# A change to a kernel

A Trainium2 kernel in raw Bass. Each change is traced through the code before it is run; then its result is given, and at the end why.

## The inputs

From the reference program:

~~~python
D_MODEL = 2048
BATCH = 1
SEQ = 512
DEPTH = 1
HEAD_DIM = 128
MIX_W = D_MODEL
RET_HEADS = (MIX_W // 2) // HEAD_DIM
RET_W = RET_HEADS * HEAD_DIM
RET_CHUNK = 128
DSA_HEADS = (MIX_W // 2) // HEAD_DIM
DSA_KV_HEADS = 2
DSA_W = DSA_HEADS * HEAD_DIM
DSA_KV_W = DSA_KV_HEADS * HEAD_DIM
IDX_HEADS = 16
IDX_DIM = 64
TOPK_MAX = 256
Q_BLOCK = 128
D_FF = 4 * D_MODEL
N_MOD = 6
IN_SPLITS = (RET_W, RET_W, RET_W, RET_W,
             DSA_W, DSA_KV_W, DSA_KV_W,
             IDX_HEADS * IDX_DIM, IDX_DIM, IDX_HEADS)
IN_WIDTH = sum(IN_SPLITS)
EPS = 1e-6
kernel_name = "hybrid_retention_dsa_adaln_block"
_drawn_inputs = setup_inputs
def setup_inputs(seed: int = 0) -> dict:
    key = jax.random.key(seed)
    ks = jax.random.split(key, 16)
    nrm = jax.random.normal
    f32 = jnp.float32
    return {
        "x": nrm(ks[0], (BATCH, SEQ, D_MODEL), f32),
        "c": nrm(ks[1], (BATCH, D_MODEL), f32),
        "w_ada": nrm(ks[2], (DEPTH, D_MODEL, N_MOD * D_MODEL), f32) * (0.5 * D_MODEL ** -0.5),
        "b_ada": nrm(ks[3], (DEPTH, N_MOD * D_MODEL), f32) * 0.01,
        "norm1_g": 1.0 + 0.02 * nrm(ks[4], (DEPTH, D_MODEL), f32),
        "norm2_g": 1.0 + 0.02 * nrm(ks[5], (DEPTH, D_MODEL), f32),
        "w_in": nrm(ks[6], (DEPTH, D_MODEL, IN_WIDTH), f32) * (D_MODEL ** -0.5),
        "ret_beta": 1.0 + 0.02 * nrm(ks[7], (DEPTH, RET_W), f32),
        "q_norm_g": 1.0 + 0.02 * nrm(ks[8], (DEPTH, HEAD_DIM), f32),
        "k_norm_g": 1.0 + 0.02 * nrm(ks[9], (DEPTH, HEAD_DIM), f32),
        "idx_k_norm_g": 1.0 + 0.02 * nrm(ks[10], (DEPTH, IDX_DIM), f32),
        "dsa_beta": 1.0 + 0.02 * nrm(ks[11], (DEPTH, DSA_W), f32),
        "w_out": nrm(ks[12], (DEPTH, MIX_W, D_MODEL), f32) * (MIX_W ** -0.5),
        "w_mlp1": nrm(ks[13], (DEPTH, D_MODEL, D_FF), f32) * (D_MODEL ** -0.5),
        "w_mlp2": nrm(ks[14], (DEPTH, D_FF, D_MODEL), f32) * (D_FF ** -0.5),
    }
def setup_inputs(seed=0):
    import zlib
    import numpy as np
    out = dict(_drawn_inputs(seed))
    spreads = {}
    factors = {'b_ada': 3.281,
     'norm1_g': 8.0,
     'norm2_g': 21.226,
     'ret_beta': 36.558,
     'q_norm_g': 8.0,
     'k_norm_g': 8.0,
     'idx_k_norm_g': 8.0,
     'dsa_beta': 25.912}
    for name, (base, spread) in spreads.items():
        noise = np.random.default_rng([zlib.crc32(name.encode()), seed]).standard_normal(out[name].shape)
        drawn = base * np.exp(spread * noise) if base else spread * noise
        out[name] = __import__('jax').numpy.asarray(drawn.astype(out[name].dtype))
    for name, factor in factors.items():
        out[name] = (out[name] * factor).astype(out[name].dtype)
    return out
~~~

## The kernel

This version passes the check below. Parts that the changes do not touch are left out, as marked.

~~~python
import math
import numpy as np
import concourse.bass as bass
from concourse import mybir
F32 = mybir.dt.float32
F32R = mybir.dt.float32r
ALU = mybir.AluOpType
ACT = mybir.ActivationFunctionType
AX = mybir.AxisListType
P = 128
L = 512
D = 2048
NB = L // P
KT = D // P
FF = 4 * D
HEADS = 8
KV = 2
PER_KV = HEADS // KV
HW = HEADS * P
IDX_HEADS, IDX_DIM = 16, 64
TOPK = L // 4
EPS = 1e-6
DROP = -3.0e38
TAKEN = -3.4e38
COL_RQ, COL_RK, COL_RV, COL_RG = 0, HW, 2 * HW, 3 * HW
COL_DQ = 4 * HW
COL_DK = COL_DQ + HW
COL_IQ = COL_DK + 2 * KV * P
COL_IK = COL_IQ + IDX_HEADS * IDX_DIM
SMALL = IDX_DIM + IDX_HEADS
HI, LO = 0, 1
PASSES = ((HI, HI), (HI, LO), (LO, HI))
V_C, V_N1, V_N2, V_RB, V_DB, V_QG, V_KG, V_IG, V_ROWS = 0, 16, 32, 48, 56, 64, 65, 66, 67
C_ID, C_CAUSAL, C_NEG, C_ONES, C_COS, C_SIN, C_QDEC, C_KDEC, C_END = (
    0, 128, 256, 384, 512, 768, 1024, 1056, 1088)
U_SMALL, U_IQ, U_LOOP, PER_G = 4, 5, 7, 10
IQ_EARLY = 3
EARLY = 4 * P + IQ_EARLY * P
LATE = P + SMALL
IQ_ORDER = (0, 1, 2, 7, 3, 4, 5, 6)
Q_SMALL, Q_IQ = 4 * U_SMALL, 4 * U_IQ
U_WO = U_LOOP + KV * PER_G
U_MLP = U_WO + 8
PER_C = 8
STEPS = FF // 1024
# ... lines 46 to 59 stand in the diff
        return
    eng.wait_ge(sem, value)
class Steps:
    def __init__(self, eng, sem):
        self.eng, self.sem, self.n = eng, sem, 0
    def step(self, ins):
        ins.then_inc(self.sem, 1)
        self.n += 1
    def link(self, ins):
        self.step(ins)
        self.eng.wait_ge(self.sem, self.n)
    def wait(self):
        self.eng.wait_ge(self.sem, self.n)
def build(nc, x, vecs, b_ada, consts, w_ada, w_in, w_out, w_mlp1, w_mlp2, out):
    base = 16512
    def at(name, offset, shape, dt=F32):
        return nc.alloc_sbuf_tensor_at(name, shape, dt, offset=base + offset)
    h = at("h", 0, [P, KT, 2, L], F32R)
    raw = at("raw", 65536, [P, 2, 4096])
    w_hi = at("w_hi", 98304, [P, 4, 1024], F32R)
    w_lo = at("w_lo", 114688, [P, 4, 1024], F32R)
    XR = 131072
    resid = at("resid", XR, [P, KT, L])
    iqT = at("iqT", XR, [P, 8, L])
    y_raw = at("y_raw", XR, [P, HEADS, L])
    kT = at("kT", XR + 16384, [P, KV, L])
    v_nat = at("v_nat", XR + 20480, [P, NB, KV * P])
    qT = at("qT", XR + 24576, [P, PER_KV, L])
    RB = XR + 32768
    con = at("con", RB, [P, C_END])
    cursor = [RB + 4 * C_END]
    def small(name, *shape):
        t = at(name, cursor[0], [P, *shape])
        cursor[0] += -(-4 * math.prod(shape) // 32) * 32
        return t
    bias_cols = small("bias_cols", 6 * KT)
    vec = small("vec", V_ROWS + 1)
    mod = small("mod", 6 * KT)
    gain = small("gain", 2, KT)
    csilu = small("csilu", 2, KT)
    half = small("half", 8)
    mx = small("mx", 8)
    sums = small("sums", 8)
    ms = small("ms", 16)
    m8 = small("m8", 8)
    bn6 = small("bn6", NB, 6)
    bn2 = small("bn2", NB, 2)
    w_idx = small("w_idx", NB, IDX_HEADS)
    RC = RB + 4352 + 2048
    acc = at("acc", RC, [P, 2, L])
    ada = at("ada", RC + 4096, [P, 2, 1024])
    score = at("score", RC + 12288, [P, 1280])
    pT = at("pT", RC + 12288, [P, 1280])
    masks = at("masks", RC + 17408, [P, 1280])
    nat = at("nat", RC + 22528, [P, NB, L])
    prob = at("prob", RC + 22528, [P, 1280])
    k_nat = at("k_nat", RC + 22528, [P, NB, KV * P])
    ik_nat = at("ik_nat", RC + 26624, [P, NB, IDX_DIM])
    ik2 = at("ik2", RC + 27648, [P, NB, 2, IDX_DIM])
    ikT = at("ikT", RC + 30720, [P, L])
    v_cur = at("v_cur", RC + 32768, [P, NB, P])
    rstd1 = at("rstd1", RC + 32768, [P, L])
    x_junk = at("x_junk", RC + 12288, [P, D])
    rows = at("rows", RC + 20480, [P, 2, P])
    rot = at("rot", RC + 34816, [P, 2, 256])
    junk = at("junk", RC + 34816, [P, L])
    stage = at("stage", RC + 36864, [P, 2, L])
    tmp1 = at("tmp1", RC + 36864, [P, 2, L])
    diag1 = at("diag1", RC + 36864, [P, NB, P])
    x_nat = at("x_nat", 65536 + 16384, [P, 2, D])
    first = [at("ada_first0", 12 * 4096, [P, 2048]), at("ada_first1", 14 * 4096, [P, 2048]),
             at("ada_first2", RC + 4096, [P, 2048]), at("ada_first3", RC + 22528, [P, 2048])]
    ret = at("ret", RC, [P, 3, 4, NB, P])
    qkT = at("qkT", RC + 24576, [P, 2, L])
    innerT = at("innerT", RC + 28672, [P, L])
    state = at("state", RC + 30720, [P, 3, P])
# ... lines 136 to 162 left out
    rows_turned, rows_taken = sem("rows_turned"), sem("rows_taken")
    half_set, silu_exp, silu_ready = sem("half_set"), sem("silu_exp"), sem("silu_ready")
    x_turned, x_taken = sem("x_turned"), sem("x_taken")
    x_squared = sem("x_squared")
    diag_ready, rstd_spread = sem("diag_ready"), sem("rstd_spread")
    ms_ready, rstd_ready = sem("ms_ready"), sem("rstd_ready")
    scale_used, shift_used = sem("scale_used"), sem("shift_used")
    ada_scaled = sem("ada_scaled")
    ada_used = [sem("ada_used_vector"), sem("ada_used_gpsimd")]
    mod_summed, mod_taken = sem("mod_summed"), sem("mod_taken")
    t_ready, h_hi, h_ready = sem("t_ready"), sem("h_hi"), sem("h_ready")
    ik_ready, ik_turned, ikT_ready = sem("ik_ready"), sem("ik_turned"), sem("ikT_ready")
    k_ready, k_turned, kT_ready = sem("k_ready"), sem("k_turned"), sem("kT_ready")
    iq_ready, idx_done, idx_taken = sem("iq_ready"), sem("idx_done"), sem("idx_taken")
    idx_added = sem("idx_added")
    q_ready, q_turned, qT_ready = sem("q_ready"), sem("q_turned"), sem("qT_ready")
    rg_exp, stage_ready = sem("rg_exp"), sem("stage_ready")
    logits_done, logits_ready = sem("logits_done"), sem("logits_ready")
    exp_done, p_ready, p_turned, pT_ready = sem("exp_done"), sem("p_ready"), sem("p_turned"), sem("pT_ready")
    pv_done, y_ready = sem("pv_done"), sem("y_ready")
    yd_hi, yd_ready = sem("yd_hi"), sem("yd_ready")
    qk_turned, qkT_ready = sem("qk_turned"), sem("qkT_ready")
    state_done, state_ready = sem("state_done"), sem("state_ready")
    inner_done, inner_ready = sem("inner_done"), sem("inner_ready")
    o_done, z_ready, z_turned = sem("o_done"), sem("z_ready"), sem("z_turned")
    yr_hi, yr_ready = sem("yr_hi"), sem("yr_ready")
    added = sem("added")
    ss_ready, ss_summed = sem("ss_ready"), sem("ss_summed")
    t2_ready, h2_hi, h2_ready = sem("t2_ready"), sem("h2_hi"), sem("h2_ready")
    relu_done, sq_ready, mid_hi, mid_ready = sem("relu_done"), sem("sq_ready"), sem("mid_hi"), sem("mid_ready")
    out_turned, out_ready = sem("out_turned"), sem("out_ready")
    dve_step, pool_step = sem("dve_step"), sem("pool_step")
    w_in_v = w_in.rearrange("(k p) n -> p k n", p=P)
    w_out_v = w_out.rearrange("(k p) n -> p k n", p=P)
    w1_v = w_mlp1.rearrange("(k p) n -> p k n", p=P)
    w2_v = w_mlp2.rearrange("(k p) n -> p k n", p=P)
    ada_v = w_ada.rearrange("(k p) n -> p k n", p=P)
    def unit_source(u):
        if u < U_SMALL:
            return w_in_v[:, 4 * u:4 * u + 4, COL_DK:COL_DK + EARLY]
        if u == U_SMALL:
            return w_in_v[:, :, COL_IK - P:COL_IK + SMALL]
        if u < U_LOOP:
            k, col = 8 * (u - U_IQ), COL_IQ + IQ_EARLY * P
        elif u < U_WO:
            g, m = divmod(u - U_LOOP, PER_G)
            first_col = {GR_DQ: COL_DQ, GR_RG: COL_RG, GR_RQ: COL_RQ, GR_RK: COL_RK, GR_RV: COL_RV}[m // 2]
            k, col = 8 * (m % 2), first_col + 512 * g
        else:
            half_, v = divmod(u - U_WO, 4)
            return w_out_v[:, 8 * (1 - half_):8 * (2 - half_), 512 * v:512 * v + 512]
        return w_in_v[:, k:k + 8, col:col + 512]
    def is_tiles(u):
        return U_IQ <= u < U_LOOP or u >= U_WO
    def raw_chunk(u, j):
        slot = raw[:, u % 2, :]
        if u <= U_SMALL:
            width = 4 * LATE if u == U_SMALL else EARLY
            return slot[:, width * j:width * j + width]
        if is_tiles(u):
            return slot.rearrange("p (k n) -> p k n", k=8)[:, :, P * j:P * j + P]
        return slot[:, 1024 * j:1024 * j + 1024]
    def split_chunk(w, u, j):
        if u <= U_SMALL:
            return w[:, j, 0:4 * LATE if u == U_SMALL else EARLY]
        if is_tiles(u):
            return w[:, j, :].rearrange("p (k n) -> p k n", k=8)
        return w[:, j, :]
    def span(i):
        return P * (i + 1)
    MASK_AT = [0, 128, 384, 768]
    SCORE_AT = [0, 0, 256, 640]
    LOGIT_AT = [(0, 0), (1, 0), (0, 128), (2, 0)]
    TURN_AT = [(0, 0), (1, 0), (2, 0), (1, 384)]
    PT_AT = [0, 512, 896, 1152]
    TURN_ORDER = (0, 1, 3, 2)
# ... lines 239 to 252 stand in the diff
        def _(sp):
            def ada_piece(n, k):
                piece, col = 4 * n + k, 2 * D + 512 * n
                if piece == 0:
                    sp.wait_ge(scale_used, 16)
                for used in ada_used:
                    need(sp, used, piece)
                sp.dma_start(ada[:].rearrange("p e (k n) -> p (e k) n", k=2),
                             ada_v[:, 4 * k:4 * k + 4, col:col + 512]).then_inc(ada_landed, 16)
            def store(g, gr, tb):
                use = 12 * g + 4 * (gr - 1) + tb
                sp.wait_ge(stage_ready, use + 1)
                sp.dma_start(ret_dram[gr - 1, P * tb:P * tb + P, 512 * g:512 * g + 512],
                             stage[:, use % 2, :]).then_inc(ret_stored[use % 2], 16)
            def store_v(g):
                sp.wait_ge(v_taken, 4 * g + 4)
                sp.dma_start(ret_dram[3, :, 512 * g:512 * g + 512].rearrange("(b p) n -> p b n", p=P),
                             nat[:]).then_inc(v_stored, 16)
            def load_head(k):
                g = k // 4
                if k < 3:
                    sp.wait_ge(y_ready, HEADS)
                    sp.wait_ge(mod_taken, 8 + ADA_ACCS)
                else:
                    sp.wait_ge(z_ready, k - 2)
                for s in range(2):
                    sp.wait_ge(ret_stored[s], 96 * (g + 1))
                sp.wait_ge(v_stored, 16 * (g + 1))
                for kind in range(4):
                    sp.dma_start(ret[:, k % 3, kind], ret_dram[kind, :, P * k:P * k + P]
                                 .rearrange("(b p) d -> p b d", p=P)).then_inc(ret_landed[k % 3], 16)
            def slot(q):
                if Q_LOOP <= q < Q_WO:
                    g, r = divmod(q - Q_LOOP, PER_GQ)
                    if 16 <= r < 20:
                        store(g, GR_RG, r - 16)
                    if r in (23, 31):
                        for tb in range(NB):
                            store(g, GR_RQ if r == 23 else GR_RK, tb)
                    if r == 39:
                        store_v(g)
                for n, k in ada_pieces_at(q + 1):
                    ada_piece(n, k)
            def after_unit(u):
                if u == U_WO - 1:
                    for k in range(3):
                        load_head(k)
                    sp.wait_ge(yd_ready, HEADS)
                    sp.wait_ge(xT_stored, 16)
                    sp.dma_start(resid[:], xT_dram).then_inc(resid_landed, 16)
                for k in {U_WO: (3,), U_WO + 1: (4, 5), U_WO + 2: (6, 7)}.get(u, ()):
                    load_head(k)
            def load_unit(u):
                need(sp, lo_done, 4 * (u - 1))
                rows, width = (4, EARLY) if u < U_SMALL else (KT, LATE) if u == U_SMALL else (8, 512)
                dst = raw[:, u % 2, 0:rows * width].rearrange("p (k n) -> p k n", k=rows)
                sp.dma_start(dst, unit_source(u)).then_inc(raw_landed[u % 2], 16)
            def first_piece(cc, t):
                s, sec = divmod(t, 2)
                need(sp, shift_used if sec else scale_used, 4 * cc + s - 1)
                col = D * (1 - sec) + 512 * cc
                sp.dma_start(first[t % 4][:].rearrange("p (k n) -> p k n", k=4),
                             ada_v[:, 4 * s:4 * s + 4, col:col + 512]).then_inc(first_landed[t % 4], 16)
            sp.dma_start(con[:], consts).then_inc(const_landed, 16)
            for s in range(2):
                sp.dma_start(x_nat[:, s, :], x[P * s:P * s + P, :]).then_inc(x_landed[s], 16)
            for t in range(4):
                first_piece(0, t)
            for s in range(2):
                sp.wait_ge(x_turned, 4 * s + 4)
                sp.wait_ge(x_squared, s + 1)
                sp.dma_start(x_nat[:, s, :], x[P * (s + 2):P * (s + 3), :]).then_inc(x_landed[s], 16)
            for t in range(4, 8):
                first_piece(0, t)
            load_unit(0)
            for cc in range(1, 4):
# ... lines 329 to 341 left out
                    slot(q)
                after_unit(u - 2)
            with sp.Fori(0, STEPS) as c:
                for m in range(PER_C):
                    u = U_MLP + m
                    sp.wait_ge(lo_done, 4 * (u - 1) + 4 * PER_C * c)
                    if m < 4:
                        a, hf = divmod(m, 2)
                        src = w1_v[:, 8 * hf:8 * hf + 8, bass.ds(1024 * c + 512 * a, 512)]
                    else:
                        src = w2_v[:, bass.ds(8 * c, 8), 512 * (m - 4):512 * (m - 3)]
                    sp.dma_start(raw[:, u % 2, :].rearrange("p (k n) -> p k n", k=8),
                                 src).then_inc(raw_landed[u % 2], 16)
        @block.scalar
        def _(act):
            def split_hi(u, j, trip=0):
                need(act, chunk_used, 4 * (u - 1) + j + 1 + 4 * PER_C * trip)
                if j == 0:
                    act.wait_ge(raw_landed[u % 2], 16 * (u // 2 + 1) + 16 * (PER_C // 2) * trip)
                act.activation(split_chunk(w_hi, u, j), raw_chunk(u, j), ACT.Copy).then_inc(hi_done, 1)
            def h_high(kt):
                act.wait_ge(t_ready, kt + 1)
                act.activation(h[:, kt, HI, :], tmp1[:, kt % 2, :], ACT.Identity,
                               bias=mod[:, kt:kt + 1]).then_inc(h_hi, 1)
            def softmax_exp(hd):
                act.wait_ge(logits_ready, hd + 1)
                for i in range(NB):
                    at_ = MASK_AT[i]
                    act.activation(prob[:, at_:at_ + span(i)], prob[:, at_:at_ + span(i)], ACT.Exp,
                                   bias=mx[:, 4 + i:5 + i], accum_out=sums[:, i:i + 1]).then_inc(exp_done, 1)
            def take_pT(hd):
                for kb in TURN_ORDER:
                    (bank, col), width = TURN_AT[kb], L - P * kb
                    act.wait_ge(p_turned, 3 * hd + bank + 1)
                    act.activation(pT[:, PT_AT[kb]:PT_AT[kb] + width], pa[:, bank, col:col + width],
                                   ACT.Copy).then_inc(pT_ready, 1)
            def take_iq(tile, place, bank, q):
                act.wait_ge(chunk_used, q + 1)
                if place == 0:
                    act.wait_ge(xT_stored, 16)
                    act.wait_ge(h_ready, KT)
                act.activation(iqT[:, tile, :], bank, ACT.Copy).then_inc(iq_ready, 1)
            def take_group(g, group, done):
                for tb in range(NB):
                    if tb < 3:
                        act.wait_ge(proj_done, 3 * (1 + group + 5 * g) + tb + 1)
                    else:
                        act.wait_ge(chunk_used, Q_LOOP + PER_GQ * g + 8 * group + 8)
                    if tb == 0 and group == 0:
                        need(act, v_stored, 16 * g)
                        act.wait_ge(ik_turned, 1)
                    if tb == 0 and group == 1:
                        act.wait_ge(q_turned, 4 * g + 4)
                    if tb == 0 and group == 4:
                        act.wait_ge(p_turned, 12 * g + 12)
                    act.activation(nat[:, tb, :], pj[:, tb, :], ACT.Copy).then_inc(done, 1)
            def before_split(q):
                if Q_LOOP <= q < Q_WO:
                    g, r = divmod(q - Q_LOOP, PER_GQ)
                    if r in (7, 15):
                        take_group(g, r // 8, proj_free)
                    if r == 39:
                        take_group(g, 4, v_taken)
            def scale_ada(n, k):
                act.wait_ge(ada_landed, 16 * (4 * n + k + 1))
                for i in range(2):
                    tile = ada[:, 1, 512 * i:512 * i + 512]
                    act.activation(tile, tile, ACT.Copy,
                                   scale=csilu[:, 0, 4 * k + 2 + i:4 * k + 3 + i]).then_inc(ada_scaled, 1)
            def gate_exp(g, tb):
                use = 12 * g + tb
                act.wait_ge(proj_free, 12 + 16 * g + tb + 1)
                need(act, ret_stored[use % 2], 16 * (use // 2))
                act.activation(stage[:, use % 2, :], nat[:, tb, :], ACT.Exp, scale=-1.0).then_inc(rg_exp, 1)
            def index_relu(n):
                i, hh = ITEMS[n]
                act.wait_ge(idx_done, n + 1)
                need(act, idx_added, n - 1)
                act.activation(stage[:, n % 2, 0:span(i)], pa[:, n % 4, 0:span(i)], ACT.Relu).then_inc(idx_taken, 1)
            def slot(q):
                for n, k in ada_pieces_at(q):
                    scale_ada(n, k)
                if q == Q_SMALL - 1:
                    for t in range(IQ_EARLY):
                        take_iq(t, t, pa[:, t, :], q)
                if q == Q_IQ - 1:
                    take_iq(IQ_ORDER[3], 3, pa[:, 3, :], q)
                if Q_IQ + 4 <= q < Q_LOOP:
                    j = q - Q_IQ - 4
                    take_iq(IQ_ORDER[4 + j], 4 + j, pj[:, j, :], q)
                for n in items_at(q):
                    index_relu(n)
                if Q_LOOP <= q < Q_WO:
                    g, r = divmod(q - Q_LOOP, PER_GQ)
                    for tb in {15: (0, 1), 17: (2,), 18: (3,)}.get(r, ()):
                        gate_exp(g, tb)
                    if r in LOGITS_AT:
                        softmax_exp(4 * g + LOGITS_AT.index(r))
                    if r in TURNS_AT:
                        take_pT(4 * g + TURNS_AT.index(r))
                if q == Q_WO - 1:
                    act.wait_ge(chunk_used, Q_WO)
                    act.wait_ge(y_ready, HEADS)
                    for t in range(HEADS):
                        act.activation(h[:, 8 + t, HI, :], y_raw[:, t, :], ACT.Copy).then_inc(yd_hi, 1)
                if Q_WO <= q < Q_WO + 16 and q % 2 == 0:
                    for b in range(2):
                        act.wait_ge(qk_turned, q - Q_WO + b + 1)
                        act.activation(qkT[:, b, :], pa[:, b, :], ACT.Copy).then_inc(qkT_ready, 1)
                if Q_WO + 3 <= q < Q_WO + 16 and q % 2:
                    retention_hi((q - Q_WO - 3) // 2)
                if q == Q_WO + 15:
                    retention_hi(7)
            def retention_hi(k):
                act.wait_ge(z_turned, k + 1)
                act.activation(h[:, k, HI, :], pa[:, 0, :], ACT.Copy,
                               scale=vec[:, V_RB + k:V_RB + k + 1]).then_inc(yr_hi, 1)
            act.dma_start(rows[0:96, 0, :], b_ada).then_inc(rows_landed, 16)
            act.dma_start(rows[0:V_ROWS, 1, :], vecs).then_inc(rows_landed, 16)
            act.wait_ge(rows_taken, 2)
            act.activation(csilu[:, 1, :], vec[:, V_C:V_C + KT], ACT.Exp, scale=-1.0).then_inc(silu_exp, 1)
            for tb in range(NB):
                act.wait_ge(x_landed[tb % 2], 16 * (tb // 2 + 1))
                need(act, x_squared, tb)
                act.activation(x_junk[:], x_nat[:, tb % 2, :], ACT.Square,
                               accum_out=ms[:, tb:tb + 1]).then_inc(x_squared, 1)
                for q in range(4):
                    act.wait_ge(x_turned, 4 * tb + q + 1)
                    act.activation(resid[:, 4 * q:4 * q + 4, P * tb:P * tb + P],
                                   pj[:, q, :].rearrange("p (k t) -> p k t", k=4), ACT.Copy).then_inc(x_taken, 1)
            for q in range(4):
                split_hi(0, q)
            for cc in range(4):
                for m in range(4):
                    h_high(4 * cc + m)
                for q in range(4 * cc + 4, 4 * cc + 8):
                    split_hi(q // 4, q % 4)
                    slot(q - 4)
            for q in range(20, Q_MLP):
                before_split(q - 4)
                split_hi(q // 4, q % 4)
                slot(q - 4)
            for j in range(4):
                split_hi(U_MLP, j)
            for kt in range(KT):
                act.wait_ge(t2_ready, kt + 1)
                act.activation(h[:, kt, HI, :], relu[:, kt % 2, :], ACT.Identity,
                               bias=mod[:, 48 + kt:49 + kt]).then_inc(h2_hi, 1)
            def relu_tile(n, c):
                a, j = divmod(n, 4)
                act.wait_ge(chunk_used, 4 * (U_MLP + 2 * a + 1) + j + 1 + 32 * c)
                if isinstance(c, int) and c == 0 and n < 2:
                    act.wait_ge(h2_ready, KT)
                else:
                    act.wait_ge(sq_ready, 8 * c + n - 1)
                act.activation(relu[:, n % 2, :], (pa if a else pj)[:, j, :], ACT.Relu).then_inc(relu_done, 1)
            def mid_high(n, c):
                act.wait_ge(sq_ready, 8 * c + n + 1)
                act.activation(mid[:, n, HI, :], sq[:, n % 2, :], ACT.Copy).then_inc(mid_hi, 1)
            def output(t):
                act.wait_ge(out_turned, t + 1)
                need(act, out_stored[t % 2], 16 * (t // 2))
                act.activation(out_nat[:, t % 2, :], (pa if t // 4 % 2 else pj)[:, t % 4, :],
                               ACT.Copy).then_inc(out_ready, 1)
                act.wait_ge(out_ready, t + 1)
                act.dma_start(out[:, P * t:P * t + P].rearrange("(b p) d -> p b d", p=P),
                              out_nat[:, t % 2, :].rearrange("p (b d) -> p b d", b=NB)).then_inc(out_stored[t % 2], 16)
            def mlp_step(c, from_chunk, last=False):
                for qn in range(from_chunk, 32):
                    split_hi(U_MLP + qn // 4, qn % 4, c)
                    if 8 <= qn < 12 or 16 <= qn < 20:
                        n = qn - 8 if qn < 12 else qn - 12
                        relu_tile(n, c)
                        if n > 0:
                            mid_high(n - 1, c)
                        if n == 7:
                            mid_high(n, c)
                    if last and qn > 20:
                        output(qn - 21)
# ... lines 521 to 530 left out
        def _(pool):
# ... lines 532 to 560 left out
            def slot(q):
                for n, k in ada_pieces_at(q):
# ... lines 563 to 587 left out
        def _(dve):
# ... lines 589 to 722 left out
            def index_item(n):
                i, hh = ITEMS[n]
# ... lines 725 to 758 left out
                use = 12 * g + tb
                s_ = stage[:, use % 2, :]
                dve.wait_ge(rg_exp, 4 * g + tb + 1)
                own.link(dve.tensor_scalar(s_, s_, 1.0, None, ALU.add))
                own.link(dve.reciprocal(s_, s_))
                dve.tensor_tensor(s_, s_, nat[:, tb, :], ALU.mult).then_inc(stage_ready, 1)
            def take_rotated(g, gr):
                dec = C_QDEC if gr == GR_RQ else C_KDEC
                for tb in range(NB):
                    use = 12 * g + 4 * (gr - 1) + tb
                    x3 = pj[:, tb, :].rearrange("p (h d two) -> p h d two", h=4, two=2)
                    s3 = stage[:, use % 2, :].rearrange("p (h d two) -> p h d two", h=4, two=2)
                    cos = con[:, C_COS + 64 * tb:C_COS + 64 * tb + 64].unsqueeze(1).to_broadcast([P, 4, 64])
                    sin = con[:, C_SIN + 64 * tb:C_SIN + 64 * tb + 64].unsqueeze(1).to_broadcast([P, 4, 64])
                    r0 = rot[:, 0, :].rearrange("p (h d) -> p h d", h=4)
                    r1 = rot[:, 1, :].rearrange("p (h d) -> p h d", h=4)
                    bank_ready(U_LOOP + PER_G * g + 2 * gr + 1, 1 + gr + 5 * g, tb)
                    own.step(dve.tensor_tensor(r0, x3[:, :, :, 0], cos, ALU.mult))
                    own.link(dve.tensor_tensor(r1, x3[:, :, :, 1], sin, ALU.mult))
                    need(dve, ret_stored[use % 2], 16 * (use // 2))
                    own.step(dve.tensor_tensor(s3[:, :, :, 0], r0, r1, ALU.subtract))
                    own.wait()
                    own.step(dve.tensor_tensor(r0, x3[:, :, :, 0], sin, ALU.mult))
                    dve.tensor_tensor(r1, x3[:, :, :, 1], cos, ALU.mult).then_inc(proj_free, 1)
                    own.wait()
                    dve.wait_ge(proj_free, 8 + 16 * g + 4 * gr + tb + 1)
                    own.link(dve.tensor_tensor(s3[:, :, :, 1], r0, r1, ALU.add))
                    sh = stage[:, use % 2, :].rearrange("p (h d) -> p h d", h=4)
                    d_ = con[:, dec + 8 * tb + 4 * g:dec + 8 * tb + 4 * g + 4].unsqueeze(2).to_broadcast([P, 4, P])
                    dve.tensor_tensor(sh, sh, d_, ALU.mult).then_inc(stage_ready, 1)
            def masked_logits(hd):
                for i in (0, 2, 1, 3):
                    bank, col = LOGIT_AT[i]
                    dve.wait_ge(logits_done, 3 * hd + bank + 1)
                    own.step(dve.tensor_tensor_reduce(
                        prob[:, MASK_AT[i]:MASK_AT[i] + span(i)], pa[:, bank, col:col + span(i)],
                        masks[:, MASK_AT[i]:MASK_AT[i] + span(i)], 1.0, -3.0e38, ALU.add, ALU.max, mx[:, i:i + 1]))
                own.wait()
                dve.tensor_scalar(mx[:, 4:8], mx[:, 0:4], -1.0, None, ALU.mult).then_inc(logits_ready, 1)
            def normalise(hd):
                dve.wait_ge(exp_done, 4 * hd + 4)
                own.link(dve.reciprocal(sums[:, 4:8], sums[:, 0:4]))
                for i in range(NB):
                    p_i = prob[:, MASK_AT[i]:MASK_AT[i] + span(i)]
                    dve.tensor_scalar(p_i, p_i, sums[:, 4 + i:5 + i], None, ALU.mult).then_inc(p_ready, 1)
            def take_y(hd):
                dve.wait_ge(pv_done, hd + 1)
                dve.tensor_scalar(y_raw[:, hd, :], pa[:, 3, :], vec[:, V_DB + hd:V_DB + hd + 1], None,
                                  ALU.mult).then_inc(y_ready, 1)
            def later_piece(n, k):
                piece = 4 * n + k
                dve.wait_ge(ada_landed, 16 * (piece + 1))
                if k > 0:
                    dve.wait_ge(ada_used[0], piece)
                for i in range(2):
                    src, c_col = ada[:, 0, 512 * i:512 * i + 512], csilu[:, 0, 4 * k + i:4 * k + i + 1]
                    if k == 0 and i == 0:
                        own.link(dve.tensor_scalar(acc[:, 0, :], src, c_col, None, ALU.mult))
                    elif i == 0:
                        own.link(dve.scalar_tensor_tensor(acc[:, 0, :], src, c_col, acc[:, 0, :], ALU.mult, ALU.add))
                    else:
                        dve.scalar_tensor_tensor(acc[:, 0, :], src, c_col, acc[:, 0, :], ALU.mult,
                                                 ALU.add).then_inc(ada_used[0], 1)
            rounds_done = 0
            for q in range(Q_WO):
                for n in ada_sum_at(q - 1):
                    take_mod(n)
                if q == Q_SMALL - 1:
                    take_kv()
                if q == Q_SMALL + 1:
                    scale_k()
                if q == Q_SMALL + 2:
                    take_kT()
                if q == Q_IQ - 1:
                    take_small()
                if q == Q_IQ + 1:
                    scale_small()
                if q == Q_IQ + 2:
                    take_ikT()
                for n in items_at(q):
                    index_item(n)
                if q >= Q_LOOP:
                    g, r = divmod(q - Q_LOOP, PER_GQ)
                    if r == 7:
                        square_q(g)
                    if r in (9, 10):
                        scale_q(g, (0, 1) if r == 9 else (2, 3))
                    if r == Q_TURN_AT:
                        take_qT(g)
                    if 16 <= r < 20:
                        silu_gate(g, r - 16)
                    if r == 18:
                        own.step(dve.tensor_copy(v_cur[:], v_nat[:, :, P * g:P * g + P]))
                        if g == 0:
                            own.step(dve.tensor_copy(masks[:, 0:P], neg))
                        own.wait()
                    if r in (23, 31):
                        take_rotated(g, GR_RQ if r == 23 else GR_RK)
                    if r in OUTS_AT:
                        take_y(4 * g + OUTS_AT.index(r))
                    if r in LOGITS_AT:
                        masked_logits(4 * g + LOGITS_AT.index(r))
                    if r - 1 in LOGITS_AT:
                        normalise(4 * g + LOGITS_AT.index(r - 1))
                if Q_TOPK <= q < Q_TOPK + len(ROUNDS):
                    for _ in range(ROUNDS[q - Q_TOPK]):
                        topk_round(rounds_done)
                        rounds_done += 1
                for n, k in ada_pieces_at(q):
                    later_piece(n, k)
            dve.wait_ge(mod_taken, 8 + ADA_ACCS)
            fold(0, 1, 4 * KT, V_N2, KT)
            for t in range(HEADS):
                dve.wait_ge(yd_hi, t + 1)
                dve.tensor_tensor(h[:, 8 + t, LO, :], y_raw[:, t, :], h[:, 8 + t, HI, :].bitcast(F32),
                                  ALU.subtract).then_inc(yd_ready, 1)
            def add_out(v, last):
                t = v % KT
                dve.wait_ge(chunk_used, 4 * U_WO + v + 1)
                if v == 0:
                    dve.wait_ge(resid_landed, 16)
                if last:
                    dve.wait_ge(added, v - KT + 1)
                dve.scalar_tensor_tensor(resid[:, t, :], pj[:, t % 4, :], mod[:, 2 * KT + t:2 * KT + t + 1],
                                         resid[:, t, :], ALU.mult, ALU.add).then_inc(added, 1)
                if last:
                    dve.wait_ge(added, v + 1)
                    if t == 0:
                        own.link(dve.tensor_tensor(ss[:], resid[:, t, :], resid[:, t, :], ALU.mult))
                    else:
                        own.link(dve.tensor_tensor(sq[:, 0, :], resid[:, t, :], resid[:, t, :], ALU.mult))
                        if t < KT - 1:
                            own.link(dve.tensor_tensor(ss[:], ss[:], sq[:, 0, :], ALU.add))
                        else:
                            dve.tensor_tensor(ss[:], ss[:], sq[:, 0, :], ALU.add).then_inc(ss_ready, 1)
            def ret_state(k):
                dve.wait_ge(state_done, k + 1)
                dve.tensor_copy(state[:].rearrange("p a b -> p (a b)"), pa[:, 2, 0:3 * P]).then_inc(state_ready, 1)
            def ret_inner(k):
                dve.wait_ge(inner_done, k + 1)
                dve.tensor_tensor(innerT[:].rearrange("p (n c) -> p n c", n=NB),
                                  pa[:, 3, :].rearrange("p (n c) -> p n c", n=NB),
                                  causal.unsqueeze(1).to_broadcast([P, NB, P]), ALU.mult).then_inc(inner_ready, 1)
            def ret_norm(k):
                dve.wait_ge(o_done, k + 1)
                for n in range(NB):
                    own.step(dve.bn_stats(bn6[:, n, :], pa[:, 3, P * n:P * n + P]))
                own.wait()
                for n in range(NB):
                    own.step(dve.bn_aggr(bn2[:, n, :], bn6[:, n, :]))
                own.wait()
                dve.tensor_scalar(ms[:, 0:NB], bn2[:, :, 1], EPS, None, ALU.add).then_inc(ms_ready, 1)
                dve.wait_ge(rstd_ready, 6 + k)
                for n in range(NB):
                    own.step(dve.tensor_scalar(z[:, n, :], pa[:, 3, P * n:P * n + P], bn2[:, n, 0:1], ms[:, n:n + 1],
                                               ALU.subtract, ALU.mult))
                own.wait()
                dve.tensor_tensor(z[:], z[:], ret[:, k % 3, 0], ALU.mult).then_inc(z_ready, 1)
            def ret_low(k):
                dve.wait_ge(yr_hi, k + 1)
                dve.scalar_tensor_tensor(h[:, k, LO, :], pa[:, 0, :], vec[:, V_RB + k:V_RB + k + 1],
                                         h[:, k, HI, :].bitcast(F32), ALU.mult, ALU.subtract).then_inc(yr_ready, 1)
            for r in range(16):
                add_out(r, False)
                k, odd = divmod(r, 2)
                if not odd:
                    if k > 0:
                        ret_norm(k - 1)
                    ret_state(k)
                else:
                    ret_inner(k)
                    if k > 0:
                        ret_low(k - 1)
            ret_norm(7)
            ret_low(7)
            for r in range(16, 32):
                add_out(r, True)
            dve.wait_ge(ss_summed, 1)
            dve.tensor_scalar(ms[:, 0:NB], pa[:, 2, 0:NB], 1.0 / D, EPS, ALU.mult, ALU.add).then_inc(ms_ready, 1)
            spread(ms, diag2, 14)
            dve.wait_ge(rstd_spread, 2)
            for kt in range(KT + 1):
                if kt < KT:
                    modulate(kt, 1, resid, pa[:, 2, :], relu, 3 * KT, t2_ready, h2_hi, h2_ready, 0)
                if kt > 0:
                    modulate(kt - 1, 1, resid, pa[:, 2, :], relu, 3 * KT, t2_ready, h2_hi, h2_ready, 1)
            def mlp_step(c, last):
                for n in range(9):
                    if n < 8:
# ... lines 948 to 958 left out
                for t in range(KT):
                    v, j = divmod(t, 4)
# ... lines 961 to 967 left out
        def _(pe):
            def product(dst, lhs, rhs, start, stop):
                for n, (a, b) in enumerate(PASSES):
# ... lines 971 to 1096 left out
            def index_item(n):
                i, hh = ITEMS[n]
# ... lines 1099 to 1109 left out
            for q in range(Q_IQ, Q_LOOP):
                hf, j = divmod(q - Q_IQ, 4)
# ... lines 1112 to 1131 left out
            def head_logits(hd):
                g, j = divmod(hd, PER_KV)
# ... lines 1134 to 1160 left out
            for q in range(Q_LOOP, Q_WO):
                g, r = divmod(q - Q_LOOP, PER_GQ)
# ... lines 1163 to 1172 left out
                if r in TURNS_AT:
                    p_transposes(4 * g + TURNS_AT.index(r))
                if r in OUTS_AT:
                    head_out(4 * g + OUTS_AT.index(r))
                if r in LOGITS_AT:
                    head_logits(4 * g + LOGITS_AT.index(r))
                for n in ada_sum_at(q):
                    later_mod(n)
            def ret_turn(k):
# ... lines 1182 to 1185 left out
                for b, kind in enumerate((1, 2)):
# ... lines 1187 to 1217 left out
            for r in range(32):
                half_, t = divmod(r, KT)
# ... lines 1220 to 1225 left out
                if r < 16:
                    k, odd = divmod(r, 2)
# ... lines 1228 to 1249 left out
            def mlp_step(c, final=False):
                for m in range(4):
                    a, hf = divmod(m, 2)
# ... lines 1253 to 1323 left out
~~~

## The check

Each version is built for the chip and then run in the instruction-level simulator with its race detector on. The run must end, and the outputs must be finite and agree with the reference within bounds. A version can fail by a data race, a semaphore race, a deadlock, NaN or inf, wrong values, a read of memory that it has not written, or a refusal by the build. The simulator fills memory that was never written with NaN and refuses most reads of bytes that still belong to an earlier tile. The race detector takes semaphore waits and drains, with what follows from them, as order. Queue order serves between TensorE's matmuls and transposes, except in the row-tile case below; on another engine it does not order a compute instruction's write after an earlier compute instruction's read, whatever the distance. It also counts as data races, when nothing orders them, two engines on one PSUM bank and 32-partition quadrant, reads included; two matmuls from different row tiles of one tiling mode into one bank and quadrant; and two Pool instructions in which different Q7 cores both read or both write the same 16 partitions, the cores being counted from each operand's start partition. A wait on an engine's compute instruction covers its earlier compute instructions. Most reads of SBUF or PSUM bytes last written under another tensor's name are refused, padding included.

## Change 1, to the kernel above

~~~diff
--- before.py
+++ after.py
@@ -46,14 +46,16 @@
 GR_DQ, GR_RG, GR_RQ, GR_RK, GR_RV = range(5)
 Q_LOOP, Q_WO, Q_MLP = 4 * U_LOOP, 4 * U_WO, 4 * U_MLP
 PER_GQ = 4 * PER_G
-LOGITS_AT = (19, 22, 27, 30)
-TURNS_AT = (21, 26, 29, 34)
-OUTS_AT = (22, 27, 30, 35)
+LOGITS_AT = (20, 24, 28, 32)
+TURNS_AT = (23, 27, 30, 35)
+OUTS_AT = (24, 28, 31, 36)
 Q_TURN_AT = 11
-Q_TOPK = 31
-ROUNDS = (4, 4, 4, 4, 3, 3, 3, 3, 4, 3, 3, 3, 3, 2, 2)
-Q_INDEX, ITEMS_PER_Q = 24, 4
-Q_ADA = 17
+Q_TOPK = 30
+ROUNDS = (2, 2, 2, 2, 3, 4, 3, 3, 2, 3, 3, 3, 3, 3, 3, 3, 4)
+Q_INDEX = 24
+INDEX_ITEMS = (6, 6, 6, 6, 4, 4, 4, 4, 4, 4)
+ADA_SLOTS = [(q, q, q + 1, q + 2, q + 3) for q in (17, 21, 25)] + [(29, 29, 30, 30, 31)] \
+    + [(q, q + 1, q + 2, q + 3, q + 4) for q in range(46, 106, 5)]
 ADA_ACCS = 16
 def need(eng, sem, value):
     if isinstance(value, int) and value <= 0:
@@ -239,14 +241,12 @@
     ITEMS = [(i, 2 * t + m) for part in range(2) for i in (1, 2, 3)
              for t in IQ_ORDER[4 * part:4 * part + 4] for m in range(2)]
     def items_at(q):
-        return range(ITEMS_PER_Q * (q - Q_INDEX), ITEMS_PER_Q * (q - Q_INDEX + 1)) \
-            if 0 <= q - Q_INDEX < len(ITEMS) // ITEMS_PER_Q else ()
+        m = q - Q_INDEX
+        return range(sum(INDEX_ITEMS[:m]), sum(INDEX_ITEMS[:m + 1])) if 0 <= m < len(INDEX_ITEMS) else ()
     def ada_pieces_at(q):
-        n, k = divmod(q - Q_ADA, 5)
-        return [(n, k)] if 0 <= n < ADA_ACCS and k < 4 else []
+        return [(n, k) for n, slots in enumerate(ADA_SLOTS) for k in range(4) if slots[k] == q]
     def ada_sum_at(q):
-        n, k = divmod(q - Q_ADA, 5)
-        return [n] if 0 <= n < ADA_ACCS and k == 4 else []
+        return [n for n, slots in enumerate(ADA_SLOTS) if slots[4] == q]
     block = nc.Block()
     with block:
         @block.sync
~~~

### Trace

1. The diff, in order.
 - `LOGITS_AT`, `TURNS_AT`, `OUTS_AT`: the attention steps move to later slots r (PSUM `pa`, buffers `prob`, `pT`, `y_raw`).
 - `Q_TOPK`, `ROUNDS`: top-k starts at q=30 and takes 17 slots (`score`, `masks`).
 - `INDEX_ITEMS` replaces four items per slot (`pa[:, n % 4]`, `stage`, `idx_*` semaphores).
 - `ADA_SLOTS` replaces the regular spacing of 5 (`ada`, `acc`, `ada_landed`, `ada_scaled`, `ada_used`, `mod_*`).
 - `items_at`, `ada_pieces_at`, `ada_sum_at` are rewritten to read the tables.

2. Constants: Q_SMALL=16, Q_IQ=20, Q_LOOP=28, PER_GQ=40, Q_WO=108. The attention slots of group 0 become logits at q=48, 52, 56, 60, turns at 51, 55, 58, 63, and outs at 52, 56, 59, 64. Each head keeps the order logits, `normalise` (r−1 in `LOGITS_AT`: 21, 25, 29, 33), turns, outs. At r=24 and r=28 an out and the next head's logits share a slot. The vector loop runs `take_y` first and the TensorE loop runs `head_out` before `head_logits`. `take_y` reads bank 3 while the logits use banks 0 to 2, so those two do not share a bank. `take_group(g, 4, ...)` waits `p_turned` 12g+12 at r=39, after the last turn at r=35. The printed lines are consistent here.

3. Top-k counts: 2+2+2+2+3+4+3+3+2 = 23, seven threes give 44, plus 4 gives 48, equal to the old total. The slots run from q=30 to q=46, and the first logits are at q=48. Item totals: 6, 12, 18, 24, 28, 32, 36, 40, 44, 48 for q=24 to 33. `ITEMS` finishes block 1 at item 31 (q=29), block 2 at item 39 (q=31), block 3 at item 47 (q=33). If the rounds take block 1 first, as the old schedule's timing fits, the score is ready at q=30. The body of `topk_round` is left out.

4. Do the second-half items have their iq tiles? Items 24 on start at q=28 and use `IQ_ORDER[4:8]`. ScalarE copies those tiles in slots q=24 to 27 (`j = q - Q_IQ - 4`), before slot 28 in its program order. This closes. `stage` is next used by `gate_exp` at r=15, q=43, after item 47 at q=33.

5. Ada slots. Groups 0 to 3: pieces at (17,17,18,19) with the sum at 20; (21,21,22,23) with 24; (25,25,26,27) with 28; (29,29,30,30) with 31. Groups 4 to 15 start at 46, 51, ..., 101, with the last sum at 105 and `take_mod` at 106, inside `range(Q_WO)`. Does the next group overwrite `acc` before its sum? `take_mod(n)` runs at the head of iteration sum+1, e.g. 21 for n=0, ahead of that iteration's `later_piece`. On VectorE that order holds, provided that the omitted `take_mod` waits on its sum.

6. What is new is two pieces in one slot, with one `ada` buffer. `ada_piece` does `for used in ada_used: need(sp, used, piece)` before its DMA. So piece p is loaded only after VectorE and GpSimd have both finished piece p−1. `ada` is [P, 2, 1024] and one piece, 4 × 512, fills it, so no second slot exists.

7. First double slot, q=17, pieces 0 and 1. ScalarE `slot(17)` runs `scale_ada(0, 0)`, then `scale_ada(0, 1)`, which waits `ada_landed` 32. The sync queue starts that DMA after `ada_used[0]` reaches 1, from `later_piece(0, 0)` in VectorE iteration 17. Ahead of it there stands `scale_k()`. Does that need ScalarE or GpSimd work queued behind piece 1? ScalarE's printed slot holds no rstd work. GpSimd's slot is left out, so this place stays open but shows no cycle. No index item exists before q=24. The slot at q=21 is alike.

8. Double slot q=25, pieces 8 and 9, which also holds items 6 to 11 (total 6 at q=24, 12 at q=25). ScalarE order in `slot(25)`: the first loop is `for n, k in ada_pieces_at(q): scale_ada(n, k)`, so `scale_ada(2, 0)` then `scale_ada(2, 1)`, and only afterwards `for n in items_at(q): index_relu(n)` for 6 to 11. `scale_ada(2, 1)` waits `ada_landed` 16·10 = 160.

9. Who brings `ada_landed` to 160? The sync queue's `ada_piece(2, 1)`, piece 9, after `ada_used[0]` ≥ 9. `later_piece` increments it once per piece (at i == 1), so 9 needs `later_piece(2, 0)`, which stands at the end of VectorE iteration q=25.

10. Before it, that same VectorE iteration runs `for n in items_at(q): index_item(n)` for 6 to 11. Can these complete while ScalarE stands at `scale_ada(2, 1)`? Item 6's relu result goes to `stage[:, 0, ...]` by `index_relu(6)`, which increments `idx_taken` and needs `idx_added` for reuse of the stage slot. The body of VectorE's `index_item` is left out. The printed handshake (ScalarE fills `stage`, posts `idx_taken`, awaits `idx_added`) shows a consumer of each staged item, and VectorE's `index_item(n)`, called per item, is the function fitted to it. It must wait for `idx_taken` ≥ 7, and ScalarE posts that only after `scale_ada(2, 1)`.

11. The ring is thus: ScalarE waits for piece 9 to land; the sync queue waits for VectorE's piece 8; VectorE waits for relu item 6; that relu is queued on ScalarE behind its wait. The Trainium skill states that the ScalarE and VectorE queues are strict FIFO, so nothing slips past. In the old schedule each slot had one piece, and its load needed only the piece of an earlier slot, so the ring could not form.

12. The same ring stands at q=29 (pieces 12 and 13, items 28 to 31) and at q=30 (pieces 14 and 15, items 32 to 35), had q=25 been passed. From q=46 each slot again has one piece. The semaphore counts of `ada_landed` stay unambiguous, since one load is in flight at a time.

13. Weighing: timing does not matter to the ring at q=25; it follows from program order on three queues, with the omitted wait in `index_item` as the only inference. No earlier printed line gives a race, an illegal operand or a bad index. The forecast is that the run stops with ScalarE, the sync queue and VectorE waiting on one another.

Verdict before the run: it deadlocks (chance of passing: 6 in 100).

### Result

The version deadlocked.

~~~text
DeadlockException: Deadlock detected!
simulate(): machine quiescent with 8 timeline(s) still parked — deadlock:
  Core 0: DVE waits for ACT, ACT waits for SP, SP waits for DVE.
  The program has branches, so an instruction said to be still to come may never run.
  Core 0: DVE is stuck at I-3444 (EventSemaphore, just before kernel.py:732): idx_taken (Sem157) is 6 and must be >= 7. ACT I-849 (Activation, kernel.py:420) would add 1, but comes 4 instructions after I-843, where ACT is stuck; 41 more instructions would add to it.
  Core 0: ACT is stuck at I-843 (Activation, kernel.py:409): ada_landed (Sem108) is 144 and must be >= 160. SP I-230 (DMACopy, kernel.py:260) would add 16, but comes 1 instruction after I-229, where SP is stuck; 54 more instructions would add to it.
  Core 0: SP is stuck at I-229 (EventSemaphore, just before kernel.py:260): ada_used_vector (Sem142) is 8 and must be >= 9. DVE I-3463 (TensorScalarPtr, kernel.py:820) would add 1, but comes 12 instructions after I-3444, where DVE is stuck; 55 more instructions would add to it.
  Core 0: PL is stuck at I-2296 (EventSemaphore, just before kernel.py:555): ada_scaled (Sem141) is 18 and must be >= 19. ACT I-843 (Activation, kernel.py:409) would add 1, but ACT is stuck at it; 109 more instructions would add to it.
  Core 0: PE is stuck at I-6408 (EventSemaphore, just before kernel.py:1107): idx_taken (Sem157) is 6 and must be >= 7. ACT I-849 (Activation, kernel.py:420) would add 1, but comes 4 instructions afte
~~~

## Trying a fix

Steps 8 to 11 found this ring: ScalarE awaits `ada_landed` 160 in `scale_ada(2, 1)`, SP `ada_used` 9, VectorE `idx_taken` 7. The relus must precede the slot's second scale; deferring that scale also cures step 12's slots 29 and 30 and keeps every ADA slot.

~~~diff
--- before.py
+++ after.py
@@ -420,5 +420,5 @@
                 act.activation(stage[:, n % 2, 0:span(i)], pa[:, n % 4, 0:span(i)], ACT.Relu).then_inc(idx_taken, 1)
             def slot(q):
-                for n, k in ada_pieces_at(q):
+                for n, k in ada_pieces_at(q)[:1]:
                     scale_ada(n, k)
                 if q == Q_SMALL - 1:
@@ -432,4 +432,6 @@
                 for n in items_at(q):
                     index_relu(n)
+                for n, k in ada_pieces_at(q)[1:]:
+                    scale_ada(n, k)
                 if Q_LOOP <= q < Q_WO:
                     g, r = divmod(q - Q_LOOP, PER_GQ)
~~~

ScalarE posts the relus of items 6 to 11 before it waits for piece 9, so VectorE reaches `later_piece(2, 0)` and SP can load that piece. Slots 29 and 30 close alike, and single-piece slots keep their order. The counts do not change. The risk lies in left-out lines: GpSimd's work behind its second piece, PSUM use by the moved sums, and the top-k and attention timing. Chance of passing: 80 in 100.

The patched version passed the check.

The patched version passed, so putting the relus before the second scale breaks the ring at q=25, and the double slots at 29 and 30 pass too. The patch cures the fault and keeps all of the change's tables. It gives up only the place of the second piece's scaling, which now follows the slot's relus. That GpSimd had no conflicting work was a guess at left-out lines. The patched version was not run on a chip.

## Why change 1 failed

The rule comes from the code and the message: each engine takes its instructions in program order, and the Trainium skill calls the ScalarE and VectorE queues strict FIFO. In the kernel before the change, the one piece in a slot needed only a piece consumed in an earlier slot. A chip would hang as well, since the same semaphore waits can never be met; the skill names unsatisfiable waits as a cause of hangs. The chip case was not run.

The trace in hindsight. The forecast was right, and by the real cause. Steps 8 to 11 decided it. Step 10 inferred the wait inside the left-out body of `index_item`; the message now shows it. Step 7's open doubt about q=17 and q=21 is settled, since `ada_landed` reached 144 and both double slots had completed. Steps 3 and 5 rested on the left-out `topk_round` and `take_mod`; the failing run stopped too early to test the top-k rounds and the later sums, and the patched version passed with both as the change set them. The rings of step 12 at q=29 and q=30 were not reached in the failing version; in the patched version ScalarE posts its relus there before it waits for the second piece.

To carry over. When a schedule change moves two loads of a single-buffered tile closer together, check that no engine, before it has consumed the first load, waits directly or through other queues on work that an engine has queued behind its own wait for the second load.
